# Tail of the second FFN: output ordering, spill reload in parts, pacing of weight sums, and semaphore sharing

A Trainium2 kernel in raw Bass, reviewed for correctness before it was run.

## The reference

~~~python
import jax, jax.numpy as jnp
from jax import lax
import numpy as np
D_MODEL = 1024
BATCH = 1
SEQ = 512
DEPTH = 1
HEAD_DIM = 64
DSA_HEADS = 8
DSA_Q_RANK = 256
DSA_KV_RANK = 128
IDX_HEADS = 4
IDX_DIM = 64
DSA_TOPK_MAX = 256
MOBA_HEADS = 8
MOBA_BLOCK = 256
MOBA_TOPK = 3
D_FF = 2816
N_MOD = 9
DSA_Q_CHUNK = 128
MOBA_Q_CHUNK = 16
EPS = 1e-6
DSA_WIDTH = DSA_HEADS * HEAD_DIM
MOBA_WIDTH = MOBA_HEADS * HEAD_DIM
IN_SPLITS = (DSA_Q_RANK, DSA_KV_RANK, IDX_DIM, IDX_HEADS, MOBA_WIDTH, MOBA_WIDTH, MOBA_WIDTH, D_MODEL, D_MODEL)
IN_WIDTH = DSA_Q_RANK + DSA_KV_RANK + IDX_DIM + IDX_HEADS + 3 * MOBA_WIDTH + 2 * D_MODEL
kernel_name = "hybrid_dsa_moba_macaron_adaln"
def rms_norm(x, g):
    xf = x.astype(jnp.float32)
    y = xf * lax.rsqrt(jnp.mean(xf * xf, axis=-1, keepdims=True) + EPS)
    return (y * g.astype(jnp.float32)).astype(x.dtype)
def layer_norm(x, g, b):
    xf = x.astype(jnp.float32)
    mu = jnp.mean(xf, axis=-1, keepdims=True)
    xc = xf - mu
    y = xc * lax.rsqrt(jnp.mean(xc * xc, axis=-1, keepdims=True) + EPS)
    return (y * g.astype(jnp.float32) + b.astype(jnp.float32)).astype(x.dtype)
def alibi_slopes(n):
    return 2.0 ** (-8.0 * (jnp.arange(n, dtype=jnp.float32) + 1.0) / n)
def modulate(h, shift, scale):
    return h * (1.0 + scale[:, None, :]) + shift[:, None, :]
def swiglu(h, w1, w3, w2):
    return (jax.nn.silu(h @ w1) * (h @ w3)) @ w2
def split_cols(p):
    offs, o = [], 0
    for w in IN_SPLITS[:-1]:
        o += w
        offs.append(o)
    return jnp.split(p, offs, axis=-1)
def dsa_attention(cq, ckv, k_idx, w_idx, w_uq, w_qidx, w_uk, w_uv):
    B, S, _ = cq.shape
    k_sel = min(DSA_TOPK_MAX, S // 4)
    qc = min(DSA_Q_CHUNK, S)
    n_chunks = S // qc
    slopes = alibi_slopes(DSA_HEADS)
    scale = HEAD_DIM ** -0.5
    q = jnp.einsum('bsr,rhd->bshd', cq, w_uq)
    q_lat = jnp.einsum('bshd,chd->bshc', q, w_uk) * scale
    q_idx = jnp.einsum('bsr,rhd->bshd', cq, w_qidx)
    w_idx = w_idx * (IDX_HEADS ** -0.5 * IDX_DIM ** -0.5)
    key_pos = jnp.arange(S)
    def chunked(a):
        return a.reshape((B, n_chunks, qc) + a.shape[2:]).swapaxes(0, 1)
    def step(args):
        ci, ql, qi, wi = args
        t = ci * qc + jnp.arange(qc)
        rel = jax.nn.relu(jnp.einsum('bqhd,bsd->bqhs', qi, k_idx))
        score = jnp.einsum('bqhs,bqh->bqs', rel, wi).astype(jnp.float32)
        score = jnp.where(key_pos[None, None, :] <= t[None, :, None], score, -jnp.inf)
        _, idx = lax.top_k(score, k_sel)
        kv = jax.vmap(lambda cc, ii: cc[ii])(ckv, idx)
        s = jnp.einsum('bqhc,bqkc->bqhk', ql, kv).astype(jnp.float32)
        dist = (t[None, :, None] - idx).astype(jnp.float32)
        s = s - slopes[None, None, :, None] * dist[:, :, None, :]
        s = jnp.where((dist >= 0)[:, :, None, :], s, -jnp.inf)
        p = jax.nn.softmax(s, axis=-1).astype(kv.dtype)
        return jnp.einsum('bqhk,bqkc->bqhc', p, kv)
    o_lat = lax.map(step, (jnp.arange(n_chunks), chunked(q_lat), chunked(q_idx), chunked(w_idx)))
    o_lat = o_lat.swapaxes(0, 1).reshape(B, S, DSA_HEADS, DSA_KV_RANK)
    o = jnp.einsum('bshc,chd->bshd', o_lat, w_uv)
    return o.reshape(B, S, DSA_WIDTH)
def moba_attention(q, k, v):
    B, S, H, Dh = q.shape
    nb = -(-S // MOBA_BLOCK)
    pad = nb * MOBA_BLOCK - S
    kp = jnp.pad(k, ((0, 0), (0, pad), (0, 0), (0, 0)))
    vp = jnp.pad(v, ((0, 0), (0, pad), (0, 0), (0, 0)))
    kb = kp.reshape(B, nb, MOBA_BLOCK, H, Dh).transpose(0, 3, 1, 2, 4)
    vb = vp.reshape(B, nb, MOBA_BLOCK, H, Dh).transpose(0, 3, 1, 2, 4)
    k_mean = jnp.mean(kb, axis=3)
    n_top = min(MOBA_TOPK, nb - 1)
    qc = min(MOBA_Q_CHUNK, S)
    n_chunks = S // qc
    slopes = alibi_slopes(MOBA_HEADS)
    scale = Dh ** -0.5
    blk_ids = jnp.arange(nb)
    off = jnp.arange(MOBA_BLOCK)
    gather = jax.vmap(jax.vmap(lambda blocks, ii: blocks[ii]))
    def step(args):
        ci, qq = args
        t = ci * qc + jnp.arange(qc)
        blk = (ci * qc) // MOBA_BLOCK
        k_own = lax.dynamic_slice_in_dim(kp, blk * MOBA_BLOCK, MOBA_BLOCK, axis=1)
        v_own = lax.dynamic_slice_in_dim(vp, blk * MOBA_BLOCK, MOBA_BLOCK, axis=1)
        s_own = jnp.einsum('bqhd,bkhd->bqhk', qq, k_own).astype(jnp.float32) * scale
        d_own = (t[:, None] - (blk * MOBA_BLOCK + off)[None, :]).astype(jnp.float32)
        s_own = s_own - slopes[None, None, :, None] * d_own[None, :, None, :]
        s_own = jnp.where((d_own >= 0)[None, :, None, :], s_own, -jnp.inf)
        if n_top == 0:
            p_own = jax.nn.softmax(s_own, axis=-1).astype(v.dtype)
            return jnp.einsum('bqhk,bkhd->bqhd', p_own, v_own)
        gate = jnp.einsum('bqhd,bhnd->bqhn', qq, k_mean).astype(jnp.float32)
        gate = jnp.where(blk_ids < blk, gate, -jnp.inf)
        _, sel = lax.top_k(gate, n_top)
        sel_h = sel.transpose(0, 2, 1, 3)
        k_sel = gather(kb, sel_h)
        v_sel = gather(vb, sel_h)
        s_past = jnp.einsum('bqhd,bhqjkd->bqhjk', qq, k_sel).astype(jnp.float32) * scale
        d_past = (t[None, :, None, None, None] - (sel[..., None] * MOBA_BLOCK + off)).astype(jnp.float32)
        s_past = s_past - slopes[None, None, :, None, None] * d_past
        s_past = jnp.where((sel < blk)[..., None], s_past, -jnp.inf)
        n_past = n_top * MOBA_BLOCK
        s_all = jnp.concatenate([s_past.reshape(B, qc, H, n_past), s_own], axis=-1)
        p = jax.nn.softmax(s_all, axis=-1).astype(v.dtype)
        p_past = p[..., :n_past].reshape(B, qc, H, n_top, MOBA_BLOCK)
        p_own = p[..., n_past:]
        return (jnp.einsum('bqhjk,bhqjkd->bqhd', p_past, v_sel)
                + jnp.einsum('bqhk,bkhd->bqhd', p_own, v_own))
    qs = q.reshape(B, n_chunks, qc, H, Dh).swapaxes(0, 1)
    o = lax.map(step, (jnp.arange(n_chunks), qs))
    return o.swapaxes(0, 1).reshape(B, S, H * Dh)
def setup_inputs(seed: int = 0) -> dict:
    key = jax.random.key(seed)
    ks = jax.random.split(key, 32)
    def nrm(k, shape, scale):
        return jax.random.normal(k, shape, jnp.float32) * scale
    def gain(k, shape):
        return 1.0 + 0.02 * jax.random.normal(k, shape, jnp.float32)
    L = DEPTH
    return {
        "x": nrm(ks[0], (BATCH, SEQ, D_MODEL), 1.0),
        "c": nrm(ks[1], (BATCH, D_MODEL), 1.0),
        "w_ada": nrm(ks[2], (L, D_MODEL, N_MOD * D_MODEL), 0.1 * D_MODEL ** -0.5),
        "b_ada": nrm(ks[3], (L, N_MOD * D_MODEL), 0.01),
        "g_ffn1": gain(ks[4], (L, D_MODEL)),
        "w1_ffn1": nrm(ks[5], (L, D_MODEL, D_FF), D_MODEL ** -0.5),
        "w3_ffn1": nrm(ks[6], (L, D_MODEL, D_FF), D_MODEL ** -0.5),
        "w2_ffn1": nrm(ks[7], (L, D_FF, D_MODEL), D_FF ** -0.5),
        "g_mix": gain(ks[8], (L, D_MODEL)),
        "w_in": nrm(ks[9], (L, D_MODEL, IN_WIDTH), D_MODEL ** -0.5),
        "g_cq": gain(ks[10], (L, DSA_Q_RANK)),
        "g_ckv": gain(ks[11], (L, DSA_KV_RANK)),
        "g_kidx": gain(ks[12], (L, IDX_DIM)),
        "b_kidx": nrm(ks[13], (L, IDX_DIM), 0.01),
        "w_uq": nrm(ks[14], (L, DSA_Q_RANK, DSA_HEADS, HEAD_DIM), DSA_Q_RANK ** -0.5),
        "w_qidx": nrm(ks[15], (L, DSA_Q_RANK, IDX_HEADS, IDX_DIM), DSA_Q_RANK ** -0.5),
        "w_uk": nrm(ks[16], (L, DSA_KV_RANK, DSA_HEADS, HEAD_DIM), DSA_KV_RANK ** -0.5),
        "w_uv": nrm(ks[17], (L, DSA_KV_RANK, DSA_HEADS, HEAD_DIM), DSA_KV_RANK ** -0.5),
        "w_proj_dsa": nrm(ks[18], (L, DSA_WIDTH, D_MODEL), DSA_WIDTH ** -0.5),
        "w_proj_moba": nrm(ks[19], (L, MOBA_WIDTH, D_MODEL), MOBA_WIDTH ** -0.5),
        "w_out": nrm(ks[20], (L, D_MODEL, D_MODEL), D_MODEL ** -0.5),
        "g_ffn2": gain(ks[21], (L, D_MODEL)),
        "w1_ffn2": nrm(ks[22], (L, D_MODEL, D_FF), D_MODEL ** -0.5),
        "w3_ffn2": nrm(ks[23], (L, D_MODEL, D_FF), D_MODEL ** -0.5),
        "w2_ffn2": nrm(ks[24], (L, D_FF, D_MODEL), D_FF ** -0.5),
        "g_final": gain(ks[25], (D_MODEL,)),
    }
def reference(x, c, w_ada, b_ada, g_ffn1, w1_ffn1, w3_ffn1, w2_ffn1, g_mix, w_in,
              g_cq, g_ckv, g_kidx, b_kidx, w_uq, w_qidx, w_uk, w_uv,
              w_proj_dsa, w_proj_moba, w_out, g_ffn2, w1_ffn2, w3_ffn2, w2_ffn2, g_final):
    B, S, _ = x.shape
    c_act = jax.nn.silu(c)
    for i in range(DEPTH):
        mods = c_act @ w_ada[i] + b_ada[i]
        sh1, sc1, gt1, sh2, sc2, gt2, sh3, sc3, gt3 = jnp.split(mods, N_MOD, axis=-1)
        h = modulate(rms_norm(x, g_ffn1[i]), sh1, sc1)
        x = x + 0.5 * (1.0 + gt1[:, None, :]) * swiglu(h, w1_ffn1[i], w3_ffn1[i], w2_ffn1[i])
        h = modulate(rms_norm(x, g_mix[i]), sh2, sc2)
        cq, ckv, kidx, widx, mq, mk, mv, ga, gb = split_cols(h @ w_in[i])
        cq = rms_norm(cq, g_cq[i])
        ckv = rms_norm(ckv, g_ckv[i])
        kidx = layer_norm(kidx, g_kidx[i], b_kidx[i])
        y_dsa = dsa_attention(cq, ckv, kidx, widx, w_uq[i], w_qidx[i], w_uk[i], w_uv[i]) @ w_proj_dsa[i]
        shp = (B, S, MOBA_HEADS, HEAD_DIM)
        y_moba = moba_attention(mq.reshape(shp), mk.reshape(shp), mv.reshape(shp)) @ w_proj_moba[i]
        y = jax.nn.sigmoid(ga) * y_dsa + jax.nn.sigmoid(gb) * y_moba
        x = x + (1.0 + gt2[:, None, :]) * (y @ w_out[i])
        h = modulate(rms_norm(x, g_ffn2[i]), sh3, sc3)
        x = x + 0.5 * (1.0 + gt3[:, None, :]) * swiglu(h, w1_ffn2[i], w3_ffn2[i], w2_ffn2[i])
    return rms_norm(x, g_final)
_drawn_inputs = setup_inputs
def setup_inputs(seed=0):
    import zlib
    import numpy as np
    out = dict(_drawn_inputs(seed))
    spreads = {}
    factors = {'g_ffn1': 2.668, 'g_ckv': 8.0, 'b_kidx': 2.989, 'g_ffn2': 7.078, 'g_final': 2.799}
    for name, (base, spread) in spreads.items():
        noise = np.random.default_rng([zlib.crc32(name.encode()), seed]).standard_normal(out[name].shape)
        drawn = base * np.exp(spread * noise) if base else spread * noise
        out[name] = __import__('jax').numpy.asarray(drawn.astype(out[name].dtype))
    for name, factor in factors.items():
        out[name] = (out[name] * factor).astype(out[name].dtype)
    return out
~~~

## The kernel before

This version passed the check below.

Parts that the change does not touch are left out, as marked.

~~~python
from contextlib import ExitStack
import concourse.bass as bass
from concourse import mybir
F32 = mybir.dt.float32
F32R = mybir.dt.float32r
ALU = mybir.AluOpType
ACT = mybir.ActivationFunctionType
AX = mybir.AxisListType
P = 128
SEQ = 512
D_MODEL = 1024
D_FF = 2816
HEADS = 8
HEAD_DIM = 64
IDX_HEADS = 4
TOPK = 128
EPS = 1e-6
KD = D_MODEL // P
KF = D_FF // P
KH = KF // 2
QT = SEQ // P
HP = HEADS // 2
N_MOD = 9
RAW = 4
SPL = 2
U_UP = [0, 108]
U_DOWN = [44, 116]
SETS = 18
QUADS = SETS // 2
BL = KD // 2
HS = SEQ // 2
DQ = 9
DW = DQ * P
DF1, DF2 = 13, 4
STD_F = (0, 1, 2, 3)
U_LAT = 60
U_QKV = 64
U_GATE = 76
U_MERGE = 92
U_OUT = 100
QKV_COL = 452
R_BADA, R_G1, R_GM, R_G2, R_GF, R_CQ, R_CKV, R_C, R_GK, R_BK = 0, 72, 80, 88, 96, 104, 106, 107, 115, 116
N_ROWS = 117
ADA_FIRST = 2 * KD
GROUPS = 4
SLOPES = [2.0 ** (-8.0 * (h + 1) / HEADS) for h in range(HEADS)]
MASKED = -1.0e30
FAR = 3.0e38
FUTURE = -3.0e38
TAKEN = -3.3e38
def build_layer(nc, x_in, c_in, w_ada, b_ada, g_ffn1, w1_ffn1, w3_ffn1, w2_ffn1, g_mix, w_in, g_cq, g_ckv,
# ... lines 52 to 54 left out
    with ctx:
# ... lines 56 to 134 left out
        w_sum = [{name: nc.dram_tensor(f"w{m}_{name}", [BL * P, QUADS * P], F32, kind="Internal").ap()
                  for name in ("s1", "s2", "s3", "s4")} for m in range(2)]
        w2_sum = {name: nc.dram_tensor(f"w2_{name}", [DW, D_MODEL // 2], F32, kind="Internal").ap()
                  for name in ("s1", "s2", "s3", "s4")}
        t_spill = nc.dram_tensor("t_spill", [P, DQ - 1, 2, HS], F32, kind="Internal").ap()
# ... lines 140 to 154 left out
        o_row = nc.dram_tensor("o_row", [D_MODEL], F32, kind="Internal").ap()
        x_spill = nc.dram_tensor("x_spill", [P, KD, SEQ], F32, kind="Internal").ap()
# ... lines 157 to 183 left out
        ps = ctx.enter_context(nc.psum_tensor("ps", [P, 8, SEQ], F32))
        B_SUM, B_MOD, B_ADA, B_Y = 4, 5, 6, 6
        U0_BANK = (6, 7, 2, 3)
        def sem(name):
            return ctx.enter_context(nc.semaphore(name))
# ... lines 189 to 277 left out
        p_act = sem("p_act")
        pt_psum = sem("pt_psum")
        pt_done = sem("pt_done")
        pv_done = sem("pv_done")
        ohi_done = sem("ohi_done")
        olo_done = sem("olo_done")
        sg_done = sem("sg_done")
        mg_free = sem("mg_free")
        mg_y = sem("mg_y")
        yhi_done = sem("yhi_done")
        ylo_done = sem("ylo_done")
        rows_in = sem("rows_in")
        fin_row_in = sem("fin_row_in")
        xtok_psum = sem("xtok_psum")
        acc_sq = sem("acc_sq")
        fin_act = sem("fin_act")
        s_out_act = sem("s_out_act")
        fin_dve = sem("fin_dve")
        s_out = sem("s_out")
        kept = sem("kept")
        x_back = [sem(f"x_back{i}") for i in range(2)]
        t_back = [sem(f"t_back{i}") for i in range(2)]
        t_step = sem("t_step")
        thi_done = sem("thi_done")
        tlo_done = sem("tlo_done")
        shifted = sem("shifted")
        first_copied = sem("first_copied")
        second_copied = sem("second_copied")
        s1_summed = sem("s1_summed")
        s2_summed = sem("s2_summed")
        s34_summed = sem("s34_summed")
        blk_in = {name: sem(f"{name}_in") for name in ("a", "s1", "s2", "d", "b", "s3", "s4")}
        bhi_done = sem("bhi_done")
        blo_done = sem("blo_done")
        prod_done = sem("prod_done")
        pre_done = sem("pre_done")
        comb_done = sem("comb_done")
# ... lines 315 to 327 left out
        N_UNITS = U_DOWN[1] + 2 * KD
        def done(u):
            return u + 1 + SPL
        def split(u):
# ... lines 332 to 352 left out
        ROUNDS = U_LAT // 4
        ROUNDS_MIX = (U_UP[1] - U_LAT) // 4
# ... lines 355 to 405 left out
        def dve_diag(dve, dst, r, done_sem, count):
            nc.vector.reciprocal(r, r).then_inc(rstd_done, 1)
            dve.wait_ge(rstd_done, count)
            nc.vector.tensor_tensor(dst.rearrange("p (t n) -> p t n", t=QT), ident[:, :].unsqueeze(1).broadcast_to([P, QT, P]),
                                    r.unsqueeze(2).broadcast_to([P, QT, P]), ALU.mult).then_inc(done_sem, 1)
        def act_y(act, n, k):
            nc.scalar.activation(y_hi[n][:, k, :], xT[:, k, :], ACT.Copy, scale=a_mul[:, n, k:k + 1]).then_inc(y_hi_done, 1)
# ... lines 413 to 443 left out
        def act_h(act, n, u):
            act.wait_ge(sum_done, n)
            nc.scalar.activation(rtok[:, :], ps[:, B_SUM, 0:QT], ACT.Sqrt, bias=eps[:, :], scale=1.0 / D_MODEL).then_inc(sqrt_done, 1)
            if n == 2:
                act_warm(act, ACT.Silu)
            for k in range(KD):
# ... lines 450 to 452 left out
                elif n == 1:
                    act.wait_ge(unit_done, done(u + 1))
                nc.scalar.activation(h_hi[:, k, :], scaled_tile(n, k), ACT.Identity,
                                     bias=mods[:, 24 * n + k:24 * n + k + 1]).then_inc(hhi_done, 1)
# ... lines 457 to 465 left out
        PLACE = {"a": 0, "s1": 1, "s2": 3, "d": 4, "b": 5, "s3": 6, "s4": 9}
        LAST_PRODUCT = 7 * SETS
        BANKS = ((0, 4, 5, 1), (2, 6, 7, 3))
        def number(name, q, m):
            if isinstance(q, int) and q == 0 and m == 0 and name in ("a", "s1"):
                return 1 if name == "a" else 2
# ... lines 472 to 486 left out
        def block_hi(act, name, q, m):
            n = number(name, q, m)
            act.wait_ge(blk_in[name], 32 * q + 16 * (m + 1))
            if first_set(q, m):
                if name == "a":
                    act.wait_ge(unit_done, done(U_UP[1] + 6))
                if name == "b":
                    act.wait_ge(unit_done, done(U_UP[1] + 7))
                if name == "d":
                    act.wait_ge(lo_done, split(U_UP[1] + 7))
            elif second_set(q, m) and name in ("a", "s1"):
                act.wait_ge(prod_done, number(name, 0, 0))
            elif last_set(q, m) and name == "s4":
                act.wait_ge(prod_done, number("s4", q, 0))
            elif not (first_set(q, m) and name == "s4"):
                act.wait_ge(prod_done, n - 7)
            nc.scalar.activation(tiles_of_block(blk_hi[name]), blk_raw[name][:, :, :], ACT.Copy).then_inc(bhi_done, 1)
        def block_lo(dve, name, q, m):
            dve.wait_ge(bhi_done, number(name, q, m))
            nc.vector.tensor_tensor(tiles_of_block(blk_lo[name]), blk_raw[name][:, :, :], tiles_of_block(blk_hi[name]).bitcast(F32),
                                    ALU.subtract).then_inc(blo_done, 1)
# ... lines 508 to 522 left out
        def down_quarter(name):
            f0 = DF1 if name in ("a", "c") else DF2
            c0 = D_MODEL // 2 if name in ("a", "b") else 0
            return w2_ffn2[0][f0 * P:f0 * P + DW, c0:c0 + D_MODEL // 2]
        def act_down_copy(act, i):
            if i == 0:
                act.wait_ge(s2_summed, 32)
            name, src = (("s1", "c"), ("s3", "a"), ("s2", "a"), ("s4", "b"))[i]
            act.dma_start(w2_sum[name], down_quarter(src), max_dma_last_dim=2048).then_inc(second_copied, 16)
        def pool_down_sums(pool, stage):
            if stage == 0:
                pool.wait_ge(second_copied, 128)
                pool.dma_start(w2_sum["s1"], down_quarter("d"), accum_op=ALU.add, max_dma_last_dim=2048).then_inc(s1_summed, 16)
            if stage == 1:
                for third in range(3):
                    rows_ = slice(third * DW // 3, (third + 1) * DW // 3)
                    pool.wait_ge(prod_done, number("a", *((0, 1) if third == 0 else (third, 0))))
                    pool.dma_start(w2_sum["s3"][rows_, :], down_quarter("c")[rows_, :], accum_op=ALU.add,
                                   max_dma_last_dim=2048).then_inc(s1_summed, 16)
                pool.wait_ge(s1_summed, 96)
                for third in range(3):
                    rows_ = slice(third * DW // 3, (third + 1) * DW // 3)
                    pool.wait_ge(prod_done, number("a", 3 + third, 0))
                    pool.dma_start(w2_sum["s2"][rows_, :], w2_sum["s1"][rows_, :], accum_op=ALU.add,
                                   max_dma_last_dim=2048).then_inc(s2_summed, 16)
                pool.wait_ge(s2_summed, 80)
                for third in range(3):
                    rows_ = slice(third * DW // 3, (third + 1) * DW // 3)
                    pool.wait_ge(prod_done, number("a", 6 + third, 0))
                    pool.dma_start(w2_sum["s4"][rows_, :], w2_sum["s2"][rows_, :], accum_op=ALU.add,
                                   max_dma_last_dim=2048).then_inc(s1_summed, 16)
        def act_weight_copy(act, i):
            m, name = i % 2, ("s1", "s3", "s2", "s4")[i // 2]
            src = quarter({"s1": "c", "s2": "a", "s3": "a", "s4": "b"}[name], m)
            act.dma_start(w_sum[m][name], src, max_dma_last_dim=1152)                .then_inc(first_copied if name in ("s1", "s3") else second_copied, 16)
        def token_diff(dve, t):
            t1, t2, t3, t4 = [x[:, :, :] for x in t_raw]
            if t == 1:
                dve.wait_ge(unit_done, done(U_UP[1] + 1))
                nc.vector.tensor_tensor(t1, u_a[:, :, 0:HS], u_a[:, :, HS:SEQ], ALU.subtract).then_inc(t_step, 1)
            if t == 2:
# ... lines 564 to 581 left out
        def token_hi(act, t):
# ... lines 583 to 586 left out
            if t == 4:
                act.wait_ge(unit_done, done(U_UP[1] + 7))
            dst = (t1_hi[:, :, :], t2_hi[:, :, :], t3_hi[:, :, :], h_hi[:, T4_AT[0], T4_AT[1]])[t - 1]
            nc.scalar.activation(dst, t_raw[t - 1][:, :, :], ACT.Copy).then_inc(thi_done, 1)
# ... lines 591 to 605 left out
        def product(pe, name, q, m, bank, fresh):
            pe.wait_ge(blo_done, number(name, q, m))
            t_hi, t_lo = tokens_of(name)
            dst = ps[:, bank, 0:HS]
            for kk in range(BL):
# ... lines 611 to 613 left out
                last = nc.tensor.matmul(dst, lo, t_hi[:, kk, :], start=False, stop=kk == BL - 1, skip_group_check=not fresh)
            last.then_inc(prod_done, 1)
        def late_product(pe, q, m):
            pe.wait_ge(comb_done, 8 * q + (4 * m + 3))
# ... lines 618 to 643 left out
        def act_first_product(act, q, m):
            act.wait_ge(prod_done, number("a", q, m))
            if not first_set(q, m):
                act.wait_ge(comb_done, 8 * q + (4 * m - 1))
            nc.scalar.activation(x1_sb[:, :], ps[:, BANKS[m][0], 0:HS], ACT.Copy).then_inc(pre_done, 1)
        def act_corner(act, q, m):
            act.wait_ge(prod_done, number("b", q, m))
            if m == 0:
                if not first_set(q, m):
# ... lines 653 to 666 left out
        def act_ghi(act, q):
            act.wait_ge(qg_done, q + 1)
            nc.scalar.activation(upper_tile(g_hi, q, slice(0, SEQ), DF2), tmp[:, 2:3, :], ACT.Copy)
            nc.scalar.activation(upper_tile(g_hi, q, slice(0, HS), DF1), tmp[:, 3:4, 0:HS], ACT.Copy).then_inc(qghi_done, 1)
        def dve_middle(dve, q, m):
            dve.wait_ge(prod_done, number("s2", q, m))
            if not first_set(q, m):
                dve.wait_ge(comb_done, 8 * q + 4 * m)
            dve.wait_ge(pre_done, 4 * q + (2 * m + 1))
            nc.vector.tensor_tensor(u1_sb[:, :], ps[:, BANKS[m][3], 0:HS], x1_sb[:, :], ALU.subtract).then_inc(comb_done, 1)
        def dve_lower(dve, q, m):
            dve.wait_ge(prod_done, number("s3", q, m))
            dve.wait_ge(comb_done, 8 * q + (4 * m + 1))
            if m == 1:
# ... lines 681 to 692 left out
        def dve_upper(dve, q, m):
            dve.wait_ge(prod_done, number("s4", q, m))
            nc.vector.tensor_tensor(tmp[:, 2 * m, HS:SEQ], ps[:, BANKS[m][2], 0:HS], u1_sb[:, :], ALU.subtract).then_inc(comb_done, 1)
        def dve_g(dve, q):
# ... lines 697 to 700 left out
        def dve_glo(dve, q):
# ... lines 702 to 704 left out
            nc.vector.tensor_tensor(upper_tile(g_lo, q, slice(0, HS), DF1), tmp[:, 3:4, 0:HS],
                                    upper_tile(g_hi, q, slice(0, HS), DF1).bitcast(F32), ALU.subtract).then_inc(qglo_done, 1)
        def gated_diff(dve, q, m):
            late = slice(HS, SEQ)
# ... lines 709 to 715 left out
            else:
                t2, t4 = t_out[:, 0:1, :], t_out[:, 1:2, :]
                if isinstance(q, int) and q == QUADS:
                    dve.wait_ge(prod_done, LAST_PRODUCT)
                    t2, t4 = q2_raw[:, DQ - 1:DQ, :], q4_raw[:, DQ - 1:DQ, :]
                else:
# ... lines 722 to 783 left out
        STD_PART = ("std1", "std2", "std3")
        BLOCKS = [(name, q) for name in ("std1", "std2") for q in range(len(STD_F))]
        BLOCKS += [(name, q) for name in ("a", "s1", "s2", "d", "s3", "b", "s4") for q in range(DQ)]
        BLOCKS += [("std3", q) for q in range(len(STD_F))]
        STEPS = ("scale2", "c21_x1", "c22_p5", "c12_p5", "c22_x1", "scale1", "c12_p6", "scale3", "x3", "x2",
                 "c21_p4", "scale0", "x0", "x1", "p67", "c21", "c22", "p12", "c11", "fin1", "last0", "end0", "last1", "end1")
        def block_at(name, q):
            return BLOCKS.index((name, q))
        def block_done(name, q=DQ - 1):
            return done(U_DOWN[1] + block_at(name, q))
        def step_d(name):
            return 4 * SETS + 1 + STEPS.index(name)
        def block_d_hi(act, n):
# ... lines 797 to 799 left out
            if n < 4:
                act.wait_ge(prod_done, number(("d", "d", "b", "s3")[n], QUADS - 1, 1))
            else:
                act.wait_ge(unit_done, done(U_DOWN[1] + n - 4))
            nc.scalar.activation(hi_d[n % 4][:, :], raw_d[n % 4][:, :], ACT.Copy).then_inc(hi_done, 1)
        def block_d_lo(dve, n):
            if n >= len(BLOCKS):
                return
            dve.wait_ge(hi_done, U_DOWN[1] + n + 1)
            nc.vector.tensor_tensor(lo_d[n % 4][:, :], raw_d[n % 4][:, :], hi_d[n % 4][:, :].bitcast(F32), ALU.subtract).then_inc(lo_done, 1)
        LATE = slice(HS, SEQ)
# ... lines 811 to 814 left out
            return {1: q1_hi[:, :, :], 2: q2_hi[:, :, :], 3: q3_hi[:, :, :], 4: q4_hi[:, :, :]}[t], \
                {1: q1_lo, 2: q2_lo[:, :, :], 3: q3_lo, 4: q4_lo[:, :, :]}[t]
        GATED = (1, 2, 3, 4)
        def gated_count(t, part):
            return 4 + 3 * GATED.index(t) + part + 1
        def gated_hi(act, t, part):
            qs = slice(3 * part, 3 * part + 3)
            if part == 0:
                act.wait_ge(t_step, 4 + 4 * DQ)
                act.wait_ge(prod_done, LAST_PRODUCT)
                act.wait_ge(comb_done, 4 * SETS)
            if part == 0 and t in (2, 4):
                act.wait_ge(t_back[t // 2 - 1], 16)
            nc.scalar.activation(gated_parts(t)[0][:, qs], gated_raw(t)[:, qs], ACT.Copy).then_inc(thi_done, 1)
        def gated_lo(dve, t, part):
            qs = slice(3 * part, 3 * part + 3)
            hi, lo = gated_parts(t)
            dve.wait_ge(thi_done, gated_count(t, part))
            nc.vector.tensor_tensor(lo[:, qs], gated_raw(t)[:, qs], hi[:, qs].bitcast(F32), ALU.subtract).then_inc(tlo_done, 1)
        def gated_of(name):
            if name == "a":
                return g_hi[:, DF1:DF1 + DQ, 0:HS], g_lo[:, DF1:DF1 + DQ, 0:HS]
            if name == "b":
                return g_hi[:, DF2:DF2 + DQ, 0:HS], g_lo[:, DF2:DF2 + DQ, 0:HS]
            if name == "s4":
                return g_hi[:, DF2:DF2 + DQ, LATE], g_lo[:, DF2:DF2 + DQ, LATE]
            return gated_parts({"s1": 1, "s2": 2, "s3": 3, "d": 4}[name])
        D1, D2 = slice(0, SEQ), slice(SEQ, D_MODEL)
# ... lines 843 to 847 left out
        def pe_std(pe, name, q, tiles, banks):
            n, f = block_at(name, q), STD_F[q]
            pe.wait_ge(lo_done, split(U_DOWN[1] + n))
            for i, t in enumerate(tiles):
                last = pe_passes(banks[i], g_hi[:, f, t * P:(t + 1) * P], g_lo[:, f, t * P:(t + 1) * P], n,
# ... lines 853 to 856 left out
        def pe_product(pe, name, q, banks, fresh):
            n = block_at(name, q)
            t_hi, t_lo = gated_of(name)
            pe.wait_ge(lo_done, split(U_DOWN[1] + n))
            for i in range(2):
                last = pe_passes(banks[i], t_hi[:, q, i * P:(i + 1) * P], t_lo[:, q, i * P:(i + 1) * P], n,
# ... lines 863 to 874 left out
        def pe_down(pe):
# ... lines 876 to 912 left out
                    pe.wait_ge(comb_done, step_d("x2"))
                    pe_x((2, 3), (0, 1))
            pe.wait_ge(pre_done, 2 * SETS + 4)
            for q in range(DQ):
                pe_product(pe, "b", q, (6, 7), False)
            pe.wait_ge(comb_done, step_d("x1"))
            for q in range(DQ):
                pe_product(pe, "s4", q, (0, 1), True)
            def last_rows(q, i):
                n, f, t = block_at("std3", q), STD_F[q], 2 + i
                pe.wait_ge(lo_done, split(U_DOWN[1] + n))
                return pe_passes(i, g_hi[:, f, t * P:(t + 1) * P], g_lo[:, f, t * P:(t + 1) * P], n, False, q == len(STD_F) - 1, True)
            for q in range(2):
                last_rows(q, 0)
                last_rows(q, 1).then_inc(unit_done, 1)
            for i in range(2):
                last_rows(2, i)
                last_rows(3, i).then_inc(unit_done, 1)
        def act_square_sum(act, t, half_):
            cols_ = (D1, D2)[half_]
            nc.scalar.activation(squares[4 * half_ + t][:, :], out_tok[:, t, cols_], ACT.Square, accum_out=ssq[:, half_, t:t + 1])\
                .then_inc(acc_sq, 1)
        def act_root(act, t):
            return nc.scalar.activation(rtok[:, t:t + 1], ssq[:, 1, t:t + 1], ACT.Sqrt, bias=tsum[:, t:t + 1], scale=1.0 / D_MODEL)
        def act_down2(act):
            for n in range(1, len(BLOCKS)):
                block_d_hi(act, n + 3)
                name, q = BLOCKS[n]
                if name == "std2" and q < 2:
                    act.wait_ge(unit_done, block_done("std1", 3))
                    nc.scalar.activation(out_tok[:, 2 * q:2 * q + 2, D1], ps[:, 4 * q:4 * q + 2, :], ACT.Copy).then_inc(pre_done, 1)
                if name == "a" and q == 0:
                    act.wait_ge(unit_done, block_done("std2", 3))
                    nc.scalar.activation(out_tok[:, 0:2, D2], ps[:, 2:4, :], ACT.Copy).then_inc(pre_done, 1)
                if name == "std2" and q >= 1:
                    gated_hi(act, 1, q - 1)
# ... lines 949 to 965 left out
                if name == "b" and q == 7:
                    act_warm(act, ACT.Sqrt)
                    act.wait_ge(acc_sq, QT)
                    nc.scalar.activation(tsum[:, :], ssq[:, 0, :], ACT.Identity, bias=eps[:, :], scale=1.0 / D_MODEL).then_inc(acc_sq, 1)
                if name == "s4" and q == 3:
                    act.wait_ge(comb_done, step_d("c11"))
                    act_square_sum(act, 0, 1)
                    act_square_sum(act, 1, 1)
                if name == "s4" and q == 4:
                    act.wait_ge(acc_sq, QT + 3)
                    for t in range(2):
                        last = act_root(act, t)
                    last.then_inc(sqrt_done, 1)
            for i in range(2):
                act.wait_ge(comb_done, step_d(f"end{i}"))
                act_square_sum(act, 2 + i, 1)
                act.wait_ge(acc_sq, QT + 4 + i)
                act_root(act, 2 + i).then_inc(sqrt_done, 1)
            for i in range(2):
                act.wait_ge(rstd_done, 7 + i)
                act.wait_ge(comb_done, step_d("fin1"))
                nc.scalar.activation(out_tok[:, 2 + i, D1], out_tok[:, 2 + i, D1], ACT.Copy, scale=rtok[:, 2 + i:3 + i]).then_inc(fin_act, 1)
                act.wait_ge(fin_act, i + 1)
                act.dma_start(out[0, (2 + i) * P:(3 + i) * P, D1], out_tok[:, 2 + i, D1]).then_inc(s_out_act, 16)
        def dve_collect(dve, t0, cols_, y, op, after=None):
            if after is not None:
                dve.wait_ge(comb_done, step_d(after))
            dst = out_tok[:, t0:t0 + 2, cols_]
            nc.vector.tensor_tensor(dst, dst, y, op).then_inc(comb_done, 1)
        def both_scales(cols_):
            return out_scale[:, cols_].unsqueeze(1).broadcast_to([P, 2, SEQ])
        def dve_scale(dve, t0, cols_, after=None):
            dve.wait_ge(rows_in, 16)
            if after is not None:
                dve.wait_ge(comb_done, step_d(after))
            dst = out_tok[:, t0:t0 + 2, cols_]
            nc.vector.tensor_tensor(dst, dst, both_scales(cols_), ALU.mult).then_inc(comb_done, 1)
        def dve_inverse(dve, ts, count):
            dve.wait_ge(sqrt_done, count - 2)
            nc.vector.reciprocal(rtok[:, ts], rtok[:, ts]).then_inc(rstd_done, 1)
            dve.wait_ge(rstd_done, count)
        def dve_out(dve, t, cols_):
            return nc.vector.scalar_tensor_tensor(out_tok[:, t, cols_], out_tok[:, t, cols_], rtok[:, t:t + 1], fin_scale[:, cols_],
                                                  ALU.mult, ALU.mult)
        def dve_down2(dve):
            for n in range(1, len(BLOCKS)):
# ... lines 1012 to 1029 left out
                if name == "s2" and q == 1:
                    nc.vector.tensor_tensor(out_tok[:, 2:4, D2], ps[:, 0:2, :], x1_d[:, :, :], ALU.add).then_inc(comb_done, 1)
                if name == "s2" and q == 4:
                    dve_collect(dve, 2, D1, x1_d[:, :, :], ALU.subtract, "c22_p5")
# ... lines 1034 to 1057 left out
                if name == "b" and q == 0:
                    dve.wait_ge(unit_done, block_done("s3"))
                    nc.vector.tensor_tensor(p67_sb[:, :, :], ps[:, 2:4, :], both_scales(D1), ALU.mult).then_inc(comb_done, 1)
                if name == "b" and q == 1:
                    dve_collect(dve, 0, D1, p67_sb[:, :, :], ALU.add, "p67")
                if name == "b" and q == 3:
                    dve_collect(dve, 2, D1, p67_sb[:, :, :], ALU.add, "p67")
                if name == "s4" and q == 0:
                    dve.wait_ge(unit_done, block_done("b"))
                    nc.vector.tensor_tensor(p12_sb[:, :, :], ps[:, 6:8, :], both_scales(D2), ALU.mult).then_inc(comb_done, 1)
                if name == "s4" and q == 1:
                    dve_collect(dve, 0, D2, p12_sb[:, :, :], ALU.add, "p12")
                if name == "s4" and q == 3:
                    dve.wait_ge(acc_sq, QT)
                    dve.wait_ge(fin_row_in, 16)
                    nc.vector.tensor_tensor(out_tok[:, 2:4, D1], out_tok[:, 2:4, D1],
                                            fin_scale[:, D1].unsqueeze(1).broadcast_to([P, 2, SEQ]), ALU.mult).then_inc(comb_done, 1)
                block_d_lo(dve, n + 3)
                if name == "s4" and q == 7:
                    dve_inverse(dve, slice(0, 2), 6)
                    dve_out(dve, 0, slice(0, D_MODEL)).then_inc(fin_dve, 1)
                if name == "std3" and q == 0:
                    dve_out(dve, 1, slice(0, D_MODEL)).then_inc(fin_dve, 1)
            for i in range(2):
                dve.wait_ge(unit_done, done(U_DOWN[1] + block_at("std3", 2 + i)))
                nc.vector.tensor_tensor(last_y[i][:, :], ps[:, i, :], out_scale[:, D2], ALU.mult).then_inc(comb_done, 1)
                dve.wait_ge(comb_done, step_d(f"last{i}"))
                nc.vector.tensor_tensor(out_tok[:, 2 + i, D2], out_tok[:, 2 + i, D2], last_y[i][:, :], ALU.add).then_inc(comb_done, 1)
            for i in range(2):
                dve_inverse(dve, slice(2 + i, 3 + i), 7 + i)
                dve_out(dve, 2 + i, D2).then_inc(fin_dve, 1)
        def act_up2(act):
            act_pair(act, 1, 0, 0, KD)
            act_pair(act, 1, 0, 1, KD)
            act_pair_silu(act, 1, 0)
            hi_u(act, U_UP[1] + 6)
            token_shift(act, 1)
            hi_u(act, U_UP[1] + 7)
            act_pair_ghi(act, 1, 0)
            token_shift(act, 0)
            token_hi(act, 1)
            act_pair_silu(act, 1, 1)
            block_hi(act, "a", 0, 0)
# ... lines 1101 to 1175 left out
        def load_block(sp, name, q, m):
# ... lines 1177 to 1180 left out
            elif second_set(q, m) and name in ("a", "s1"):
                sp.wait_ge(blo_done, number(name, 0, 0))
            elif last_set(q, m) and name == "s4":
                sp.wait_ge(blo_done, number("s4", q, 0))
            else:
                sp.wait_ge(blo_done, n - 7)
# ... lines 1187 to 1199 left out
        def sp_sets(sp):
            for name in ("a", "s1", "s2", "d", "b", "s3"):
                load_block(sp, name, 0, 0)
            for q in range(QUADS):
                for m in range(2):
                    load_next(sp, q, m)
                    if q >= 2 and m == 0:
                        sp.wait_ge(t_step, 4 * q)
                        sp.dma_start(t_spill[:, q - 2], t_out[:, :, :]).then_inc(kept, 16)
            sp_down(sp)
        def load_d(sp, n):
            name, q = BLOCKS[n]
            if n < 3:
                sp.wait_ge(blo_done, number("b", QUADS - 1, 1))
            elif n == 3:
                sp.wait_ge(kept, 16 * (DQ + 1))
            else:
                sp.wait_ge(lo_done, split(U_DOWN[1] + n - 4))
            if name in STD_PART:
                f, c0 = STD_F[q], 0 if name == "std1" else SEQ
# ... lines 1220 to 1225 left out
        def sp_down(sp):
            def x_again(half_):
                sp.dma_start(xb[:, :, :], x_spill[:, BL - BL * half_:KD - BL * half_, :]).then_inc(x_back[half_], 16)
            for n in range(len(BLOCKS)):
                load_d(sp, n)
                if n == 2:
                    sp.wait_ge(t_step, 4 * DQ)
                    sp.dma_start(t_spill[:, DQ - 2], t_out[:, :, :]).then_inc(kept, 16)
                if n == 3:
                    sp.wait_ge(prod_done, LAST_PRODUCT)
                if n == 7:
                    sp.wait_ge(comb_done, 4 * SETS)
                    sp.dma_start(q2_raw[:, 0:DQ - 1, :], t_spill[:, :, 0, :]).then_inc(t_back[0], 16)
                if n == 13:
                    sp.wait_ge(qglo_done, QUADS)
                    sp.wait_ge(t_step, 4 + 4 * DQ)
                    sp.dma_start(out_scale[:, :], o_row.unsqueeze(0).broadcast_to([P, D_MODEL])).then_inc(rows_in, 16)
                if n == 17:
                    sp.dma_start(q4_raw[:, 0:DQ - 1, :], t_spill[:, :, 1, :]).then_inc(t_back[1], 16)
                if n == 27:
                    x_again(0)
                if n == 36:
                    sp.dma_start(fin_scale[:, :], g_final.unsqueeze(0).broadcast_to([P, D_MODEL])).then_inc(fin_row_in, 16)
                if n == block_at("s3", 4):
                    sp.wait_ge(xtok_psum, 2)
                    x_again(1)
        def pe_ada(pe, p, b, reduced=None):
            pe.wait_ge(ada_sum, p + 1)
            if reduced is not None:
                pe.wait_ge(ada_red, reduced)
            for r in range(2):
                last = nc.tensor.transpose(ps[:, B_ADA + b, r * P:(r + 1) * P], ada[:, b, 0, r * P:(r + 1) * P], ident[:, :])
            last.then_inc(ada_used, 1)
        def dve_ada_sums(dve, p, b):
            dve.wait_ge(ada_used, p + 1)
# ... lines 1261 to 1324 left out
        def pe_ffn(pe, f):
# ... lines 1326 to 1356 left out
            def down(i):
                for j in range(4):
                    pe.wait_ge(lo_done, U_DOWN[0] + 4 * i + j + 1 + RAW)
                    if j % 2 == 0:
                        pe.wait_ge(g_done, KF + 1)
# ... lines 1362 to 1403 left out
        def act_pair_silu(act, i, jp):
            act.wait_ge(unit_done, done(U_UP[1] + 4 * i + 2 * jp))
            act.wait_ge(g_done, KF + 2 * i + jp + 1)
            nc.scalar.activation(tmp[:, jp, :], ps[:, 2 * jp, :], ACT.Silu).then_inc(silu_done, 1)
# ... lines 1408 to 1420 left out
        def dve_unscale(dve, u, dst):
            for q in range(2):
                dve.wait_ge(unit_done, done(u + q))
                nc.vector.tensor_tensor(dst[q], ps[:, B_Y + q, :], tmp[:, 3, :], ALU.mult).then_inc(y_scaled, 1)
        def dve_pair(dve, f, i, jp, nk):
# ... lines 1426 to 1450 left out
        def dve_pair_g(dve, i, jp):
            dve.wait_ge(silu_done, KF + 2 * i + jp + 1)
            dve.wait_ge(unit_done, done(U_UP[1] + 4 * i + 2 * jp + 1))
            nc.vector.tensor_tensor(tmp[:, 2 + jp, :], tmp[:, jp, :], ps[:, 2 * jp + 1, :], ALU.mult).then_inc(g_done, 1)
        def dve_pair_glo(dve, i, jp):
# ... lines 1456 to 1481 left out
        def dve_down(dve):
            dve_gate(dve)
            for d in range(KD):
# ... lines 1485 to 1489 left out
                if d == KD - 1:
                    dve_mods(dve)
                dve.wait_ge(unit_done, done(U_DOWN[0] + 2 * d + 1))
                residual(dve, 0, d, d % 2)
                lo_u(dve, U_DOWN[0] + 2 * d + 3)
# ... lines 1495 to 1512 left out
        CHUNKS = (((0, 0), (1, P), (2, 3 * P)), ((3, 0),))
        SPP = len(CHUNKS)
        steps = [(b, hp, cs) for b in range(2) for hp in range(HP) for cs in CHUNKS]
        NST = len(steps)
        B_S, B_T, B_X, B_O = (0, 1), (2, 3), 6, 7
        PARTS = (((0, 1, B_X, 0, 4), (1, 1, B_X, 2 * P, 4), (0, 0, B_S[0], 0, 5), (0, 2, B_S[0], P, 5),
                  (1, 0, B_S[1], 0, 6), (1, 2, B_S[1], P, 6)),
                 ((0, 0, B_S[0], 0, 1), (1, 0, B_S[1], 0, 2)))
        SCORE_ORDER = ((0, 4, 2, 1, 3, 5), (0, 1))
# ... lines 1522 to 1533 left out
        VALUE_BANK = (B_O, B_T[0], B_T[1], B_O)
        OUT_BANK = (2, 3, 0, 1)
        IS_BANK = (0, 1, 4, 5, 6, 7)
        GATE_TILES = 2 * KD * KD
# ... lines 1538 to 1554 left out
        def _(sp):
# ... lines 1556 to 1587 left out
            with sp.Fori(0, 6) as i:
                for j in range(4):
                    load_cols(sp, U_QKV + 4 + 4 * i + j, j, w_in_v, i * (4 * P) + (QKV_COL + (4 + j) * P), 0, KD)
            for q in range(KD):
                load_unit(sp, U_MERGE + q, q % 4, w_pd_v[:, :, q * P:(q + 1) * P], w_pm_v[:, :, q * P:(q + 1) * P], KD)
            for q in range(KD):
                load_cols(sp, U_OUT + q, q % 4, w_out_v, q * P, 0, KD)
            sp_ffn(sp, 1)
            for t in range(2):
                sp.wait_ge(fin_dve, t + 1)
                sp.dma_start(out[0, t * P:(t + 1) * P, :], out_tok[:, t, :]).then_inc(s_out, 16)
            for t in (2, 3):
                sp.wait_ge(fin_dve, t + 1)
                sp.dma_start(out[0, t * P:(t + 1) * P, D2], out_tok[:, t, D2]).then_inc(s_out, 16)
            sp.wait_ge(s_out, 16 * 4)
            sp.wait_ge(s_out_act, 16 * 2)
        @block.tensor
        def _(pe):
            pe.sem_inc(unit_done, SPL)
            pe.wait_ge(c_in_done, 16)
            pe.wait_ge(const_done, 2)
            nc.tensor.transpose(ps[:, B_MOD, 0:KD], c_rows[0:KD, :], ident[0:KD, 0:KD]).then_inc(cols_psum, 1)
            pe_keep_busy(6, U0_BANK[1])
            pe.wait_ge(cols_done, 1)
            for t in range(QT):
                pe.wait_ge(x_in_done[t], 16)
                for k in range(KD):
                    last = nc.tensor.transpose(ps[:, k, t * P:(t + 1) * P], x_tok[:, t, k * P:(k + 1) * P], ident[:, :])
# ... lines 1616 to 1868 left out
        def _(act):
            act.dma_start(c_rows[0:KD, :], c_in[0].rearrange("(r n) -> r n", n=P)).then_inc(c_in_done, 16)
            load_rows(act, ((R_C, c_in), (R_BADA, b_ada), (R_G1, g_ffn1), (R_GM, g_mix), (R_G2, g_ffn2), (R_CQ, g_cq), (R_CKV, g_ckv)))
            act.dma_start(rows[R_GF:R_GF + KD, :], g_final.rearrange("(r n) -> r n", n=P)).then_inc(s_rows, 16)
            for r, src in ((R_GK, g_kidx), (R_BK, b_kidx)):
                for half in range(2):
# ... lines 1875 to 1886 left out
            act.wait_ge(tok_sum_dve, QT // 2)
            nc.scalar.activation(rtok[:, :], tsum[:, :], ACT.Sqrt, bias=eps[:, :], scale=1.0 / D_MODEL).then_inc(sqrt_done, 1)
            for k in (4, 0, 2, 6):
                act.wait_ge(xt_psum, k + 1)
# ... lines 1891 to 1925 left out
            def copy_out(u, dst, func=ACT.Copy, scale=1.0):
                act.wait_ge(unit_done, done(u))
                nc.scalar.activation(dst, ps[:, u % 4, :], func, scale=scale).then_inc(evac, 1)
            def relus(burst):
# ... lines 1930 to 2053 left out
        def _(dve):
# ... lines 2055 to 2261 left out
            for q in range(KD):
                lo_u(dve, U_MERGE + q + 2)
                dve.wait_ge(unit_done, done(U_MERGE + q))
                dve.wait_ge(sg_done, 2 * q + 2)
                m = mrg[:, q % 2]
# ... lines 2267 to 2272 left out
            for q in range(KD):
                dve_square_sum(dve, 2, q - 1)
                if q:
                    dve_y(dve, 2, q - 1)
                dve.wait_ge(unit_done, done(U_OUT + q))
                residual(dve, 1, q, OUT_BANK[q % 4])
                lo_u(dve, U_OUT + q + 2)
# ... lines 2280 to 2339 left out
_INS = ["x", "c", "w_ada", "b_ada", "g_ffn1", "w1_ffn1", "w3_ffn1", "w2_ffn1", "g_mix", "w_in", "g_cq", "g_ckv",
        "g_kidx", "b_kidx", "w_uq", "w_qidx", "w_uk", "w_uv", "w_proj_dsa", "w_proj_moba", "w_out", "g_ffn2",
        "w1_ffn2", "w3_ffn2", "w2_ffn2", "g_final"]
def kernel(**inputs):
# ... lines 2344 to 2349 left out
    for name in _INS:
        a = _np.ascontiguousarray(inputs[name])
        arrays[f"in_{name}"] = a
        args.append(nc.dram_tensor(f"in_{name}", a.shape, _mybir.dt.from_np(a.dtype), kind="ExternalInput").ap())
    args.append(nc.dram_tensor("out_x", inputs["x"].shape, _mybir.dt.float32, kind="ExternalOutput").ap())
# ... lines 2355 to 2358 left out
~~~

## The change

The change shortens the end of the kernel. The last standard rows finish all of token tile 2 before tile 3, so the last add, the square sum and the root of tile 2 can overlap the matmuls of tile 3. The `q4_raw` reload becomes three smaller DMAs with a semaphore each, the DRAM weight sums are paced slightly later, and the `g_final` row is fetched closer to its use. Two semaphores are folded into `rows_in` and `s_out` to pay for the two extra `t_back` entries.

~~~diff
--- before.py
+++ after.py
@@ -286,18 +286,16 @@
         mg_y = sem("mg_y")
         yhi_done = sem("yhi_done")
         ylo_done = sem("ylo_done")
         rows_in = sem("rows_in")
-        fin_row_in = sem("fin_row_in")
         xtok_psum = sem("xtok_psum")
         acc_sq = sem("acc_sq")
         fin_act = sem("fin_act")
-        s_out_act = sem("s_out_act")
         fin_dve = sem("fin_dve")
         s_out = sem("s_out")
         kept = sem("kept")
         x_back = [sem(f"x_back{i}") for i in range(2)]
-        t_back = [sem(f"t_back{i}") for i in range(2)]
+        t_back = [sem(f"t_back{i}") for i in range(4)]
         t_step = sem("t_step")
         thi_done = sem("thi_done")
         tlo_done = sem("tlo_done")
         shifted = sem("shifted")
@@ -535,21 +533,21 @@
                 pool.dma_start(w2_sum["s1"], down_quarter("d"), accum_op=ALU.add, max_dma_last_dim=2048).then_inc(s1_summed, 16)
             if stage == 1:
                 for third in range(3):
                     rows_ = slice(third * DW // 3, (third + 1) * DW // 3)
-                    pool.wait_ge(prod_done, number("a", *((0, 1) if third == 0 else (third, 0))))
+                    pool.wait_ge(prod_done, number("a", 1 + third, 0))
                     pool.dma_start(w2_sum["s3"][rows_, :], down_quarter("c")[rows_, :], accum_op=ALU.add,
                                    max_dma_last_dim=2048).then_inc(s1_summed, 16)
                 pool.wait_ge(s1_summed, 96)
                 for third in range(3):
                     rows_ = slice(third * DW // 3, (third + 1) * DW // 3)
-                    pool.wait_ge(prod_done, number("a", 3 + third, 0))
+                    pool.wait_ge(prod_done, number("a", 4 + third, 0))
                     pool.dma_start(w2_sum["s2"][rows_, :], w2_sum["s1"][rows_, :], accum_op=ALU.add,
                                    max_dma_last_dim=2048).then_inc(s2_summed, 16)
                 pool.wait_ge(s2_summed, 80)
                 for third in range(3):
                     rows_ = slice(third * DW // 3, (third + 1) * DW // 3)
-                    pool.wait_ge(prod_done, number("a", 6 + third, 0))
+                    pool.wait_ge(prod_done, number("a", *((7, 0), (8, 0), (8, 1))[third]))
                     pool.dma_start(w2_sum["s4"][rows_, :], w2_sum["s2"][rows_, :], accum_op=ALU.add,
                                    max_dma_last_dim=2048).then_inc(s1_summed, 16)
         def act_weight_copy(act, i):
             m, name = i % 2, ("s1", "s3", "s2", "s4")[i // 2]
@@ -823,9 +821,11 @@
                 act.wait_ge(t_step, 4 + 4 * DQ)
                 act.wait_ge(prod_done, LAST_PRODUCT)
                 act.wait_ge(comb_done, 4 * SETS)
             if part == 0 and t in (2, 4):
-                act.wait_ge(t_back[t // 2 - 1], 16)
+                act.wait_ge(t_back[0 if t == 2 else 1], 16)
+            elif t == 4:
+                act.wait_ge(t_back[1 + part], 16)
             nc.scalar.activation(gated_parts(t)[0][:, qs], gated_raw(t)[:, qs], ACT.Copy).then_inc(thi_done, 1)
         def gated_lo(dve, t, part):
             qs = slice(3 * part, 3 * part + 3)
             hi, lo = gated_parts(t)
@@ -921,14 +921,14 @@
             def last_rows(q, i):
                 n, f, t = block_at("std3", q), STD_F[q], 2 + i
                 pe.wait_ge(lo_done, split(U_DOWN[1] + n))
                 return pe_passes(i, g_hi[:, f, t * P:(t + 1) * P], g_lo[:, f, t * P:(t + 1) * P], n, False, q == len(STD_F) - 1, True)
-            for q in range(2):
-                last_rows(q, 0)
-                last_rows(q, 1).then_inc(unit_done, 1)
+            last_rows(0, 0)
+            last_rows(0, 1).then_inc(unit_done, 1)
             for i in range(2):
-                last_rows(2, i)
-                last_rows(3, i).then_inc(unit_done, 1)
+                for q in range(1, len(STD_F)):
+                    last = last_rows(q, i)
+                last.then_inc(unit_done, 1)
         def act_square_sum(act, t, half_):
             cols_ = (D1, D2)[half_]
             nc.scalar.activation(squares[4 * half_ + t][:, :], out_tok[:, t, cols_], ACT.Square, accum_out=ssq[:, half_, t:t + 1])\
                 .then_inc(acc_sq, 1)
@@ -980,14 +980,13 @@
                 act.wait_ge(comb_done, step_d(f"end{i}"))
                 act_square_sum(act, 2 + i, 1)
                 act.wait_ge(acc_sq, QT + 4 + i)
                 act_root(act, 2 + i).then_inc(sqrt_done, 1)
-            for i in range(2):
                 act.wait_ge(rstd_done, 7 + i)
                 act.wait_ge(comb_done, step_d("fin1"))
                 nc.scalar.activation(out_tok[:, 2 + i, D1], out_tok[:, 2 + i, D1], ACT.Copy, scale=rtok[:, 2 + i:3 + i]).then_inc(fin_act, 1)
-                act.wait_ge(fin_act, i + 1)
-                act.dma_start(out[0, (2 + i) * P:(3 + i) * P, D1], out_tok[:, 2 + i, D1]).then_inc(s_out_act, 16)
+            act.wait_ge(fin_act, 2)
+            act.dma_start(out[0, 3 * P:4 * P, D1], out_tok[:, 3, D1]).then_inc(s_out, 16)
         def dve_collect(dve, t0, cols_, y, op, after=None):
             if after is not None:
                 dve.wait_ge(comb_done, step_d(after))
             dst = out_tok[:, t0:t0 + 2, cols_]
@@ -1068,25 +1067,27 @@
                 if name == "s4" and q == 1:
                     dve_collect(dve, 0, D2, p12_sb[:, :, :], ALU.add, "p12")
                 if name == "s4" and q == 3:
                     dve.wait_ge(acc_sq, QT)
-                    dve.wait_ge(fin_row_in, 16)
+                    dve.wait_ge(rows_in, 32)
                     nc.vector.tensor_tensor(out_tok[:, 2:4, D1], out_tok[:, 2:4, D1],
                                             fin_scale[:, D1].unsqueeze(1).broadcast_to([P, 2, SEQ]), ALU.mult).then_inc(comb_done, 1)
                 block_d_lo(dve, n + 3)
                 if name == "s4" and q == 7:
                     dve_inverse(dve, slice(0, 2), 6)
                     dve_out(dve, 0, slice(0, D_MODEL)).then_inc(fin_dve, 1)
-                if name == "std3" and q == 0:
+                if name == "s4" and q == 8:
                     dve_out(dve, 1, slice(0, D_MODEL)).then_inc(fin_dve, 1)
             for i in range(2):
-                dve.wait_ge(unit_done, done(U_DOWN[1] + block_at("std3", 2 + i)))
+                dve.wait_ge(unit_done, done(U_DOWN[1] + block_at("std3", 1 + i)))
                 nc.vector.tensor_tensor(last_y[i][:, :], ps[:, i, :], out_scale[:, D2], ALU.mult).then_inc(comb_done, 1)
+                if i == 1:
+                    dve_inverse(dve, slice(2, 3), 7)
                 dve.wait_ge(comb_done, step_d(f"last{i}"))
                 nc.vector.tensor_tensor(out_tok[:, 2 + i, D2], out_tok[:, 2 + i, D2], last_y[i][:, :], ALU.add).then_inc(comb_done, 1)
-            for i in range(2):
-                dve_inverse(dve, slice(2 + i, 3 + i), 7 + i)
-                dve_out(dve, 2 + i, D2).then_inc(fin_dve, 1)
+            dve_out(dve, 2, D2).then_inc(fin_dve, 1)
+            dve_inverse(dve, slice(3, 4), 8)
+            dve_out(dve, 3, D2).then_inc(fin_dve, 1)
         def act_up2(act):
             act_pair(act, 1, 0, 0, KD)
             act_pair(act, 1, 0, 1, KD)
             act_pair_silu(act, 1, 0)
@@ -1239,14 +1240,16 @@
                 if n == 13:
                     sp.wait_ge(qglo_done, QUADS)
                     sp.wait_ge(t_step, 4 + 4 * DQ)
                     sp.dma_start(out_scale[:, :], o_row.unsqueeze(0).broadcast_to([P, D_MODEL])).then_inc(rows_in, 16)
-                if n == 17:
-                    sp.dma_start(q4_raw[:, 0:DQ - 1, :], t_spill[:, :, 1, :]).then_inc(t_back[1], 16)
+                if n in (17, 19, 21):
+                    part = (n - 17) // 2
+                    qs = slice(3 * part, min(3 * part + 3, DQ - 1))
+                    sp.dma_start(q4_raw[:, qs, :], t_spill[:, qs, 1, :]).then_inc(t_back[1 + part], 16)
                 if n == 27:
                     x_again(0)
-                if n == 36:
-                    sp.dma_start(fin_scale[:, :], g_final.unsqueeze(0).broadcast_to([P, D_MODEL])).then_inc(fin_row_in, 16)
+                if n == 56:
+                    sp.dma_start(fin_scale[:, :], g_final.unsqueeze(0).broadcast_to([P, D_MODEL])).then_inc(rows_in, 16)
                 if n == block_at("s3", 4):
                     sp.wait_ge(xtok_psum, 2)
                     x_again(1)
         def pe_ada(pe, p, b, reduced=None):
@@ -1596,12 +1599,14 @@
             for t in range(2):
                 sp.wait_ge(fin_dve, t + 1)
                 sp.dma_start(out[0, t * P:(t + 1) * P, :], out_tok[:, t, :]).then_inc(s_out, 16)
             for t in (2, 3):
+                if t == 2:
+                    sp.wait_ge(fin_act, 1)
+                    sp.dma_start(out[0, t * P:(t + 1) * P, D1], out_tok[:, t, D1]).then_inc(s_out, 16)
                 sp.wait_ge(fin_dve, t + 1)
                 sp.dma_start(out[0, t * P:(t + 1) * P, D2], out_tok[:, t, D2]).then_inc(s_out, 16)
-            sp.wait_ge(s_out, 16 * 4)
-            sp.wait_ge(s_out_act, 16 * 2)
+            sp.wait_ge(s_out, 16 * 6)
         @block.tensor
         def _(pe):
             pe.sem_inc(unit_done, SPL)
             pe.wait_ge(c_in_done, 16)
~~~

## The check

The check is the build for the chip, then a run in the instruction-level simulator with its race detector on. The run must end, and the outputs must be finite and agree with the reference within bounds. The ways it can end:

A. it passes
B. a data race: two accesses to the same memory (SBUF, PSUM or DRAM) that nothing orders, a PSUM bank conflict among them
C. a semaphore race: a wait that different increments can meet, or an increment or clear that is not ordered with a wait and can change what the wait sees
D. deadlock or hang: instructions wait on each other for ever, whether the build finds the cycle, the simulator stops, or the run times out
E. NaN or inf turns up in an output or on the way
F. wrong values: finite, but they differ from the reference by more than the check allows
G. a read of memory that was never written or still holds another tile's data, or an access out of bounds
H. the build refuses the kernel: no space, an operand or instruction that the hardware rules do not allow, or a check of the builder such as low-precision accumulation
I. the chip stops the program with an error

## The review, before the run

**PE order and `unit_done`.** The std3 section now increments three times instead of four: after `last_rows(0, 1)`, after tile 2, and after tile 3. BLOCKS puts std3 at 71..74, so the increments reach `done` of blocks 71, 72 and 73. DVE now waits on `block_at("std3", 1 + i)`, which is 72 and 73, so it matches. The last `block_d_hi` (block 74) needs only block 70. No visible wait needs the dropped increment.

The last three std3 blocks (72 to 74) must be resident together. The slots `n % 4` of the four std3 blocks are 3, 0, 1, 2, which are distinct, and nothing is loaded after them. Each bank still accumulates q = 0..3 in order, with stop on q = 3. DVE reads bank 0 while PE writes bank 1, so there is no bank conflict.

**DVE/ACT tail.** `comb_done` order is still last0, end0, last1, end1. `sqrt_done` is 4 after tiles 0 and 1, then 5 and 6. `dve_inverse` waits for count − 2, giving 4, 5, 6. `rstd_done` reaches 6, 7, 8.

Cycle check:
- ACT i=0 needs end0, then `rstd_done` 7.
- DVE produces 7 after block 73 and `sqrt_done` 5, and ACT signals that before it waits for 7.
- ACT i=1 needs end1, which DVE issues after the first inverse.
- DVE then waits for `sqrt_done` 6. The chain advances without a cycle.

`dve_out(dve, 2, D2)` overwrites data that ACT squared. The path is end0, square, `acc_sq` QT+4, root, `sqrt_done` 5, DVE. That orders both the read-after-write and the write-after-read. Tile 3 has the same path through 6. The reciprocal is followed by its own `rstd_done` wait, which matters because the Trainium skill (VectorE: DVE Perf Modes) says same-engine order does not protect such a read.

Moving `dve_out` of tile 1 to s4 q8 leaves it after the inverse at q7. `fin_dve` still counts tiles 0, 1, 2, 3.

**Stores.** SP issues five DMAs on `s_out` and ACT one, so `16 * 6` needs all of them. SP's store of tile 2 D1 waits for `fin_act` 1. ACT's store of tile 3 D1 waits for 2. The stored slices are disjoint from the later writes.

**`rows_in` shared by two DMAs.** The Trainium skill (DMA: Bandwidth & Descriptors) warns that two in-flight DMAs on one semaphore can satisfy a wait early. Here the second is issued at n = 56, after `load_d` has waited for the lo of block 52, which DVE does in iteration 49. DVE met `rows_in` 16 at scale2, before s2 q1 (n = 27). So the first transfer has landed before the second starts. The wait for 32 comes at s4 q3 (n = 65), well after SP issues it.

**`q4_raw` parts.** The slices are 0:3, 3:6 and 6:8, on `t_back[1..3]`. `gated_hi` for t = 4 waits for `t_back[1]` on part 0 and `t_back[1 + part]` on the others. Slice 8 comes directly from DVE. All spills are complete by the `kept` wait at n = 3. The n = 21 load needs lo of block 17, which needs ACT iteration 14. The t = 4 calls are not shown, but they come after the t = 1, 2, 3 parts, so a cycle is unlikely.

**Pool pacing.** The last wait, `number("a", 8, 1)`, is 7·17 = 119, below LAST_PRODUCT = 126. Increment counts on `s1_summed` and `s2_summed` are unchanged, and SP's w2 loads come later.

**Semaphore count.** Two added, two removed.

**Least trusted place.** `last_y[0]` is now written while PE still needs blocks 72..74 for tile 3. Before, block 72 was already finished by then. Only an overlap of `last_y` or `squares[6]` with that block's hi/lo slot, or with the f = 1 tile of `g_hi`/`g_lo`, would race. Their placement is not shown, but many larger buffers are free by then.

Chances: A 88%, B 4%, C 3%, D 3%, E 0.3%, F 0.7%, G 0.5%, H 0.4%, I 0.1%.

Forecast: A

## The result

The version passed the check. It also gave the right result on a Trainium2 chip.

## Which parts matter

Each of these was run through the same check:

- the change without its part at lines 545 to 827 (from `pool.wait_ge(prod_done, number("a", 3 + third, 0))`) of the kernel before: passed the check

## Why

**Matmul order and `unit_done`.** The std3 blocks are numbers 71 to 74 in `BLOCKS`. PE now increments `unit_done` three times there: after `last_rows(0, 1)`, after the tile 2 loop and after the tile 3 loop. These reach `done` of blocks 71, 72 and 73. DVE waits on `block_at("std3", 1 + i)`, which is 72 and 73, so each wait names the end of its own tile. Had `2 + i` stayed, the second wait would have asked for one increment that nobody issues, and DVE would have hung (not run).

**The tail between ACT and DVE.** ACT now finishes tile 2 before it starts tile 3, and it stops at `act.wait_ge(rstd_done, 7 + i)`.
- DVE issues end0 first. ACT then squares, takes the root and brings `sqrt_done` to 5 before it waits for `rstd_done` 7.
- DVE calls `dve_inverse(dve, slice(2, 3), 7)` in its second trip, waiting for 5, and then issues end1.
- ACT waits for end1 in its second trip, on the way to `sqrt_done` 6, and DVE asks for 6 only after end1.

Moving the inverse for tile 3 ahead of end1 would close a cycle: DVE would wait for `sqrt_done` 6, which ACT raises only after end1 (not run).

**In-place output.** `dve_out(dve, 2, D2)` overwrites columns that ACT squared. DVE has already waited for `sqrt_done` 5, which ACT raises after its `acc_sq` wait. The wait for last1 on `comb_done` also covers end0. For tile 3, `sqrt_done` 6 plays the same part.

**One semaphore for two row loads.** `rows_in` now counts both `out_scale` and `fin_scale`. The second DMA is issued at `n == 56`, after `load_d` has waited for the lo part of block 52. DVE makes that part in its trip 49. It had passed `rows_in` 16 at scale2, whose call is not printed but which `STEPS` puts before c12_p5, in its trip 27. The first load has therefore landed before the second starts, so the later wait for 32 means both. Issued while the first load was in flight, the second could have supplied part of the 16 (not run).

**Stores.** SP issues five DMAs on `s_out` and ACT one. The only wait on it is the total, `16 * 6`. Tile 2's D1 store waits for `fin_act` 1, and ACT's store of tile 3 waits for 2.

**`q4_raw` in three parts.** The slices 0:3, 3:6 and 6:8 each have a semaphore, and `gated_hi` for `t == 4` waits for the one its part reads. Slice 8 comes from DVE and is covered by the `t_step` wait in part 0.

**The partial run.** By its line numbers, the part left out covers the two later Pool waits and the `t_back` wait in `gated_hi`. Without it, parts 1 and 2 of `t == 4` have no wait of their own on `t_back[2]` and `t_back[3]`, and that version passed too. So the check did not need those two waits.

In the printed code nothing else waits for those two loads. Whether a line left out orders them, or the check counts later loads on SP as proof, is not settled. The same run shows that the later pacing of the second and third groups of Pool sums is not needed for the check.

The placement of `last_y` and `squares` is also not printed. That they share no live bytes with block 72 or the f = 1 tiles follows only from the pass.

## On a chip

The version gave the right result on a Trainium2 chip, but that result does not cover every timing of the DMAs. The Trainium skill (DMA: Bandwidth & Descriptors) says that completion is not first-in first-out per issuing engine, so on a chip the `q4_raw` parts, as far as the printed code shows, rest on their own `t_back` waits, even though a version without two of them passed the simulator.

## The review in hindsight

The forecast of A was right. The deciding steps were the count of three `unit_done` increments against waits on blocks 72 and 73, the walk through `sqrt_done` 4, 5, 6 and `rstd_done` 6, 7, 8, and the proof that the first `rows_in` load lands before the second is issued. Each was closed with numbers from printed lines, though the calls behind the earlier counts of `sqrt_done` and `rstd_done` and the call that makes scale2 are left out.

Two places were left on likelihood. "so a cycle is unlikely" for the `t == 4` parts depended on calls that are left out, and the placement of `last_y` could not be read. Both were marked as open, which was fair.

The review treated the new `t_back` waits as what orders the reload. For the chip that reading stands on the printed code, but the partial run shows that the check passes without two of them, so the pass is no evidence for those waits. "SP's w2 loads come later" was stated without naming a line, and SP's waits on the sums are not printed.

## What to carry to other kernels

When work is reordered so that a semaphore is raised fewer times, recount the increments and check the number in every wait on it, then walk the two engines that wait on each other with real values. When two DMAs are put on one semaphore, show that the wait for the first is passed before the second is issued, or wait only for the total. When one load is split into parts, give each part its own semaphore or wait only for the total, and let a wait order each reader behind its part; the simulator can pass without such a wait, and on a chip issue order does not replace it.
